# A change to a kernel

A Trainium2 kernel in raw Bass. Each change is traced through the code before it is run; then its result is given, and at the end why.

## The inputs

From the reference program:

~~~python
D_MODEL = 1024
BATCH = 1
SEQ = 512
DEPTH = 1
DEC_BATCH = 8
DEC_SEQ = 4
PAST_LEN = 4096
PAGE_SIZE = 128
HEAD_DIM = 64
Q_BLOCK = 128
NSA_HEADS = 8
NSA_KV_GROUPS = 2
NSA_HPG = NSA_HEADS // NSA_KV_GROUPS
CMP_LEN = 32
CMP_STRIDE = 16
CMP_HIDDEN = 2 * HEAD_DIM
SLC_LEN = 64
SLC_TOPN = 16
SLC_Q_BLOCK = 64
NSA_WIN = 512
FORCE_BONUS = 1.0e4
RWKV_HEADS = 8
RWKV_W = RWKV_HEADS * HEAD_DIM
R_DECAY = 64
R_ICLR = 64
R_GATE = 128
SHIFT_W = 3 * RWKV_W + R_DECAY + R_ICLR + R_GATE
GN_EPS = 64e-5
DIL_CONFIGS = ((128, 1), (512, 4), (2048, 16))
DIL_HPG = 4
DIL_HEADS = DIL_HPG * len(DIL_CONFIGS)
DIL_W = DIL_HEADS * HEAD_DIM
FF_HIDDEN = -(-8 * D_MODEL // (3 * 256)) * 256
NSA_Q = NSA_HEADS * HEAD_DIM
NSA_KV = 2 * NSA_KV_GROUPS * HEAD_DIM
NSA_GATE = 3 * NSA_HEADS
IN_SPLITS = (NSA_Q, NSA_KV, NSA_KV, NSA_KV, NSA_GATE, SHIFT_W, DIL_W, DIL_W, DIL_W, 3 * D_MODEL)
IN_W = sum(IN_SPLITS)
DEEPNORM_ALPHA = (2 * DEPTH) ** 0.25
DEEPNORM_BETA = (8 * DEPTH) ** -0.25
~~~

The reference program's inputs, by name, type and shape:

~~~text
x_prompt: float32 [1, 512, 1024]
x_sample: float32 [8, 4, 1024]
cache_nsa_cmp: float32 [1, 320, 2, 2, 128, 64]
cache_nsa_slc: float32 [1, 320, 2, 2, 128, 64]
cache_nsa_win: float32 [1, 8, 2, 2, 512, 64]
state_rwkv: float32 [1, 8, 8, 64, 64]
state_rwkv_shift: float32 [1, 8, 1, 1792]
cache_dil0: float32 [1, 8, 2, 4, 128, 64]
cache_dil1: float32 [1, 8, 2, 4, 512, 64]
cache_dil2: float32 [1, 8, 2, 4, 2048, 64]
page_table: int32 [8, 32]
c_prompt: float32 [1, 1024]
c_sample: float32 [8, 1024]
w_ada: float32 [1, 1024, 6144]
b_ada: float32 [1, 6144]
w_in: float32 [1, 1024, 8472]
phi_w1: float32 [1, 2, 32, 64, 128]
phi_pe: float32 [1, 2, 32, 64]
phi_w2: float32 [1, 2, 128, 64]
rw_mu: float32 [1, 1792]
rw_w0: float32 [1, 512]
rw_w2: float32 [1, 64, 512]
rw_a0: float32 [1, 512]
rw_a2: float32 [1, 64, 512]
rw_g2: float32 [1, 128, 512]
rw_kk: float32 [1, 512]
rw_ka: float32 [1, 512]
rw_rk: float32 [1, 8, 64]
rw_gn_g: float32 [1, 512]
rw_gn_b: float32 [1, 512]
w_br_a: float32 [1, 512, 1024]
w_br_b: float32 [1, 512, 1024]
w_br_c: float32 [1, 256, 1024]
w_o: float32 [1, 1024, 1024]
ln1_g: float32 [1, 1024]
ln1_b: float32 [1, 1024]
ln2_g: float32 [1, 1024]
ln2_b: float32 [1, 1024]
w_ffn1: float32 [1, 1024, 5632]
w_ffn2: float32 [1, 2816, 1024]
~~~

## The kernel

This version passes the check below. Parts that the changes do not touch are left out, as marked.

~~~python
import math
from contextlib import ExitStack
import numpy as np
import concourse.bass as bass
from concourse import mybir
P = 128
D = 1024
KD = D // P
SEQ = 512
DB, DT = 8, 4
NS = DB * DT
NT = SEQ + NS
HN = NT // 2
# ... lines 14 to 18 left out
HPG = 4
SHIFT_W = 1792
FF = 2816
ALPHA = 2.0 ** 0.25
GN_EPS = 64e-5
LN_EPS = 1e-5
BIG = 1e30
DIL = ((128, 1), (512, 4), (2048, 16))
NC_P = (SEQ - 32) // 16 + 1
NC_S = (PAST + DT - 32) // 16 + 1
NBLK = PAST // 64 + 1
TOPN = 16
MODT = 6 * KD
F32 = mybir.dt.float32
I32 = mybir.dt.int32
F32R = mybir.dt.float32r
ALU = mybir.AluOpType
ACT = mybir.ActivationFunctionType
AX = mybir.AxisListType.X
SEGMENTS = [
    ("qa", 0, 512), ("kvc", 512, 256), ("kvs", 768, 256), ("kvw", 1024, 256), ("ga", 1280, 24),
    ("pb", 1304, 1792), ("qc", 3096, 768), ("kc", 3864, 768), ("vc", 4632, 768), ("gm", 5400, 3072),
]
TILE0 = {}
TILES = {}
GROUPS = []
_t = 0
for _n, _c, _w in SEGMENTS:
    TILE0[_n], TILES[_n] = _t, -(-_w // P)
    for _o in range(0, _w, 512):
        GROUPS.append((_c + _o, min(512, _w - _o), _t + _o // P))
    _t += -(-_w // P)
NTILE = _t
TM_TILES = [TILE0["kvc"] + i for i in range(6)] + [TILE0["kc"] + i for i in range(12)]
TM_W = len(TM_TILES) * P
TM_COL = {"cmp": 0, "slc": 256, "win": 512, "kc": 768, "vc": 1536}
PROWS = [("rw_mu", 14), ("rw_w0", 4), ("rw_a0", 4), ("rw_kk", 4), ("rw_ka", 4), ("rw_rk", 4),
         ("rw_gn_g", 4), ("rw_gn_b", 4), ("ln1_g", 8), ("ln1_b", 8), ("ln2_g", 8), ("ln2_b", 8),
         ("b_ada", 48)]
PROW = {}
_r = 0
for _n, _c in PROWS:
    PROW[_n] = _r
    _r += _c
NPROW = _r
def slopes(n):
    return [2.0 ** (-8.0 * (i + 1) / n) for i in range(n)]
class Chain:
    def __init__(self, eng, sem):
        self.eng, self.sem, self.n = eng, sem, 0
    def __call__(self, ins):
        ins.then_inc(self.sem, 1)
        self.n += 1
        self.eng.wait_ge(self.sem, self.n)
def sem_maker(nc, ctx, phase):
    held = []
    def clear():
        nc.clear_and_free_semaphores(held)
        nc.all_engine_barrier()
    def make(name):
        held.append(nc.alloc_semaphore(f"{phase}_{name}"))
        return held[-1]
    ctx.callback(clear)
    return make
def sb_maker(nc, ctx, phase):
    return lambda name, shape, dt=F32: ctx.enter_context(nc.sbuf_tensor(f"{phase}_{name}", shape, dt))
def ps_maker(nc, ctx, phase):
    return lambda name, shape: ctx.enter_context(nc.psum_tensor(f"{phase}_{name}", shape, F32))
def conditioning(nc, a, m):
    with ExitStack() as ctx:
        sem, sb, ps = (f(nc, ctx, "ada") for f in (sem_maker, sb_maker, ps_maker))
        xtok = sb("xtok", [P, 5, D])
        hT = sb("hT", [P, KD, NT])
        xT = sb("xT", [P, KD, NT])
        c9 = sb("c9", [1 + DB, D])
        prow = sb("prow", [NPROW, P])
        wada = sb("wada", [P, KD, ADA_W])
        mm = sb("mm", [P, 512])
        cT = m["cT"]
        psx = ps("psx", [P, 2, 512])
# ... lines 99 to 104 stand in the diff
        xps, xev, cps, cev, mps, mev = (sem(s) for s in ("xps", "xev", "cps", "cev", "mps", "mev"))
        vch, modulated, high = sem("vch"), sem("modulated"), sem("high")
        with nc.Block() as block:
            @block.sync
            def _(sp):
                sp.dma_start(c9[0:1, :], a["c_prompt"]).then_inc(loaded, 16)
                sp.dma_start(c9[1:1 + DB, :], a["c_sample"]).then_inc(loaded, 16)
                sp.dma_start(m["ident"][:, :], a["c_ident"]).then_inc(loaded, 16)
                for k in range(KD):
                    sp.dma_start(wada[:, k, :], a["w_ada"][0, k * P:(k + 1) * P, 0:ADA_W]).then_inc(w_in[k], 16)
                    if k == 3:
                        sp.dma_start(xtok[:, 0:4, :], a["x_prompt"][0].rearrange("(t p) d -> p t d", p=P)).then_inc(xloaded, 16)
                        sp.dma_start(xtok[0:NS, 4, :], a["x_sample"].rearrange("b t d -> (b t) d")).then_inc(xloaded, 16)
                for name, rows in PROWS:
                    v = a[name][0]
                    if name == "rw_rk":
                        v = v.rearrange("h d -> (h d)")
                    sp.dma_start(prow[PROW[name]:PROW[name] + rows, :],
                                 v.rearrange("(r c) -> r c", c=P)).then_inc(ploaded, 16)
                sp.dma_start(m["headones"][:, :], a["c_headones"]).then_inc(ploaded, 16)
                sp.wait_ge(xps, KD)
                w_r = a["w_in"][0].rearrange("(k p) n -> p k n", p=P)
                c0 = [g[0] for g in GROUPS if g[2] == TILE0["pb"]][0]
                for n in range(3):
                    sp.dma_start(m["first_w"][:, n], w_r[:, :, c0 + n * P:c0 + (n + 1) * P]).then_inc(m[f"w_loaded{n}"], 16)
            @block.scalar
            def _(act):
                act.wait_ge(loaded, 48)
                nc.scalar.activation(c9[:, :], c9[:, :], ACT.Silu).then_inc(silu, 1)
                act.wait_ge(modulated, 1)
                for k in range(KD):
                    nc.scalar.activation(m["hh"][:, k], hT[:, k], ACT.Copy).then_inc(high, 1)
            @block.tensor
            def _(pe):
                pe.wait_ge(silu, 1)
                for k in range(KD):
                    i = pe.transpose(psc[:, P + k * 9:P + k * 9 + 9], c9[:, k * P:(k + 1) * P], m["ident"][0:9, 0:9])
                i.then_inc(cps, 1)
                def turn(k):
                    if k >= 2:
                        pe.wait_ge(xev, k - 1)
                    for t in range(4):
                        i = pe.transpose(psx[:, k % 2, t * P:(t + 1) * P], xtok[:, t, k * P:(k + 1) * P], m["ident"][:, :])
                    i.then_inc(xps, 1)
                for k in range(KD):
                    if k == 4:
                        pe.wait_ge(xloaded, 32)
                        for j in range(KD):
                            i = pe.transpose(psd[:, j, :], xtok[0:NS, 4, j * P:(j + 1) * P], m["ident"][0:NS, 0:NS])
                        i.then_inc(cps, 1)
                    if k >= 4:
                        turn(2 * k - 8)
                        turn(2 * k - 7)
                    if k == 0:
                        pe.wait_ge(cev, 1)
                    pe.wait_ge(w_in[k], 16)
                    modulation_step(pe, psm[:, 0, :], cT, wada[:, k, :], k).then_inc(mps, 1)
                pe.wait_ge(cev, 1)
                pe.wait_ge(ploaded, 16 * (len(PROWS) + 1))
# ... lines 164 to 169 stand in the diff
                chain(dve.memset(cT[:, :, :], 0.0))
                dve.wait_ge(cps, 1)
                dve.tensor_copy(cT[:, :, 0:1 + DB], psc[:, P:P + 72].rearrange("p (k c) -> p k c", k=KD)).then_inc(cev, 1)
                dve.wait_ge(cps, 2)
                chain(dve.tensor_copy(xT[:, :, SEQ:NT], psd[:, :, :]))
                for k in range(KD):
                    dve.wait_ge(xps, k + 1)
                    dve.tensor_copy(xT[:, k, 0:SEQ], psx[:, k % 2, :]).then_inc(xev, 1)
                dve.wait_ge(mps, KD)
                dve.tensor_copy(mm[:, :], psm[:, 0, :]).then_inc(mev, 1)
                dve.wait_ge(cps, 3)
                chain(dve.tensor_copy(m["prm"][:, :], psc[:, 0:NPROW]))
                dve.wait_ge(mps, KD + 1)
                chain(modulation_rows(dve, m, psm[:, 1, :], 0))
                chain(dve.tensor_scalar(m["modT"][:, KD:2 * KD, :], m["modT"][:, KD:2 * KD, :], 1.0, None, ALU.add))
                dve.wait_ge(xev, KD)
                modulate(dve, chain, hT, xT, m["modT"], 0, KD)
                dve.sem_inc(modulated, 1)
                for k in range(KD):
# ... lines 189 to 194 stand in the diff
    return i
def modulation_turn(pe, out, rows, ident):
    for i in range(4):
        t = pe.transpose(out[:, i * P:(i + 1) * P], rows[:, i * P:(i + 1) * P], ident[:, :])
    return t
def modulation_rows(dve, m, turned, t0):
    for j in range(4):
        r = dve.tensor_tensor(m["modT"][:, t0 + 4 * j:t0 + 4 * j + 4, :],
                              turned.rearrange("p (i j c) -> p j i c", i=4, j=4)[:, j, :, 0:1 + DB],
                              m["prm"][:, PROW["b_ada"] + t0 + 4 * j:PROW["b_ada"] + t0 + 4 * j + 4]
                              .unsqueeze(2).to_broadcast([P, 4, 1 + DB]), ALU.add)
    return r
def modulate(dve, chain, out, x, modT, shift, scale):
    for k in range(KD):
        dve.tensor_scalar(out[:, k, 0:SEQ], x[:, k, 0:SEQ], modT[:, scale + k, 0:1], modT[:, shift + k, 0:1],
                          ALU.mult, ALU.add).then_inc(chain.sem, 1)
        chain.n += 1
    xs = x[:, :, SEQ:NT].rearrange("p k (b t) -> p k b t", t=DT)
    os = out[:, :, SEQ:NT].rearrange("p k (b t) -> p k b t", t=DT)
    chain(dve.tensor_tensor(os, xs, modT[:, scale:scale + KD, 1:9].unsqueeze(3).to_broadcast([P, KD, DB, DT]), ALU.mult))
    chain(dve.tensor_tensor(os, os, modT[:, shift:shift + KD, 1:9].unsqueeze(3).to_broadcast([P, KD, DB, DT]), ALU.add))
def split_high(eng, hi, x):
    return eng.tensor_copy(hi, x)
def split_low(eng, lo, x, hi):
    return eng.tensor_tensor(lo, x, hi.bitcast(F32), ALU.subtract)
def split_product(pe, out, w, x, first, last):
    parts = ((w[0], x[0]), (w[0], x[1]), (w[1], x[0]))
    for n, (l, r) in enumerate(parts):
        for h in range(2):
            i = pe.matmul(out[:, h, 0:HN], l, r[:, h * HN:(h + 1) * HN], start=(first and n == 0), stop=(last and n == 2))
    return i
def weave(*programs):
    heads = [[next(p), i, p] for i, p in enumerate(programs)]
    while heads:
        first = min(heads, key=lambda x: (x[0], x[1]))
        try:
            first[0] = next(first[2])
        except StopIteration:
            heads.remove(first)
def split_half(pe, out, w, x, first, last):
    for n, (l, r) in enumerate(((w[0], x[0]), (w[0], x[1]), (w[1], x[0]))):
        i = pe.matmul(out, l, r, start=(first and n == 0), stop=(last and n == 2))
    return i
class Projection:
    NW = 3
    ORDER = ("pb", "kvc", "kvs", "kvw", "kc", "vc", "ga", "qa", "qc", "gm")
    UNSTORED = ("kvc", "vc")
    def __init__(self, nc, a, m, ctx):
        sem, sb, ps = (f(nc, ctx, "inp") for f in (sem_maker, sb_maker, ps_maker))
        self.nc, self.a, self.m = nc, a, m
        groups = [g for n in self.ORDER for g in GROUPS if TILE0[n] <= g[2] < TILE0[n] + TILES[n]]
        self.tiles = [(c + j * P, t0 + j, min(P, w - j * P)) for c, w, t0 in groups for j in range(-(-w // P))]
        of = lambda name: [n for n, x in enumerate(self.tiles) if 0 <= x[1] - TILE0[name] < TILES[name]]
        self.shift, self.gates = of("pb"), of("ga")
        self.token = [n for n, x in enumerate(self.tiles) if x[1] in TM_TILES]
        self.turns = sorted(self.token + self.shift + self.gates)
        self.stored_tiles = [n for n in range(len(self.tiles)) if n not in of("kvc") + of("vc")]
        self.w = sb("w", [P, self.NW, KD, P])
        self.wh, self.wl = sb("wh", [P, 2, KD, P], F32R), sb("wl", [P, 2, KD, P], F32R)
        self.o = sb("o", [P, 3, NT])
        self.tok = sb("tok", [P, 2, 5, P])
        self.pbs = sb("pbs", [NS + 1, 2, P])
        self.gate = sb("gate", [P, 5, 24])
        self.acc = ps("acc", [P, 2, 512])
        self.tb = ps("tb", [P, 512])
        self.loaded = [m[f"w_loaded{i}"] for i in range(self.NW)]
        self.high, self.low, self.done, self.evac, self.turned, self.kept, self.sig = (
            sem(s) for s in ("high", "low", "done", "evac", "turned", "kept", "sig"))
        self.stored = [sem(f"st{i}") for i in range(3)]
        self.tstored = [sem(f"ts{i}") for i in range(2)]
        self.sstored = [sem(f"ss{i}") for i in range(2)]
        self.gstored = sem("gs")
        self.ch = sem("ch")
    def at(self, n, k=0.0):
        return n - 14 if n < 14 else (n - 14 + k / KD) * PACE
    def raw(self, n):
        return self.m["first_w"][:, n] if n < self.NW else self.w[:, n % self.NW]
    def stores_before(self, n):
        return len([i for i in self.stored_tiles if i < n and i % 3 == n % 3])
    def turn_mark(self, n):
        return sum(2 if i in self.token or i in self.gates else 1 for i in self.turns if i < n)
    def sync(self, sp):
        a = self.a
        w_r = a["w_in"][0].rearrange("(k p) n -> p k n", p=P)
        def load(n):
            c, t, rows = self.tiles[n]
            if n >= self.NW:
                sp.wait_ge(self.low, n - self.NW + 1)
            sp.dma_start(self.w[:, n % self.NW, :, 0:rows], w_r[:, :, c:c + rows]).then_inc(self.loaded[n % self.NW], 16)
        for n, (c, t, rows) in enumerate(self.tiles):
            if n + self.NW < len(self.tiles):
                yield self.at(n, -3)
                load(n + self.NW)
            yield self.at(n, KD + 1)
            if n in self.stored_tiles:
                sp.wait_ge(self.evac, 2 * n + 2)
                sp.dma_start(a["PT"][t * P:t * P + rows, :], self.o[0:rows, n % 3, :]).then_inc(self.stored[n % 3], 16)
            if n - 1 in self.turns:
                yield self.at(n, KD + 4)
                self.emit(sp, n - 1)
    def emit(self, sp, n):
        a, t = self.a, self.tiles[n][1]
        if n in self.token:
            i, c = self.token.index(n), TM_TILES.index(t) * P
            sp.wait_ge(self.kept, self.turn_mark(n) + 2)
            sp.dma_start(a["TM"][0:SEQ, c:c + P].rearrange("(t p) c -> p t c", p=P), self.tok[:, i % 2, 0:4, :]).then_inc(self.tstored[i % 2], 16)
            sp.dma_start(a["TM"][SEQ:NT, c:c + P], self.tok[0:NS, i % 2, 4, :]).then_inc(self.tstored[i % 2], 16)
        elif n in self.gates:
            sp.wait_ge(self.sig, 2)
            sp.dma_start(a["GA"][SEQ:NT, :], self.gate[0:NS, 4, :]).then_inc(self.gstored, 16)
        else:
            f = self.shift.index(n)
            sp.wait_ge(self.kept, self.turn_mark(n) + 1)
            sp.dma_start(a["o_shift_p"][0, 0][:, f * P:(f + 1) * P], self.pbs[0:1, f % 2, :]).then_inc(self.sstored[f % 2], 16)
            sp.dma_start(a["o_shift_s"][0].rearrange("b o w -> (b o) w")[:, f * P:(f + 1) * P],
                         self.pbs[DT:NS + 1:DT, f % 2, :]).then_inc(self.sstored[f % 2], 16)
    def finish(self, sp):
        for s in range(3):
            sp.wait_ge(self.stored[s], 16 * len([n for n in self.stored_tiles if n % 3 == s]))
        for s in range(2):
            sp.wait_ge(self.tstored[s], 32 * (len(self.token) // 2))
            sp.wait_ge(self.sstored[s], 32 * (len(self.shift) // 2))
        sp.wait_ge(self.gstored, 16)
    def tensor(self, pe):
        ident, acc, o = self.m["ident"], self.acc, self.o
        def turn_prompt(n):
            rows = self.tiles[n][2]
            pe.wait_ge(self.evac, 2 * n + 2)
            if self.turn_mark(n):
                pe.wait_ge(self.kept, self.turn_mark(n))
            for t in range(4):
                i = pe.transpose(self.tb[:, t * P:t * P + rows], o[0:rows, n % 3, t * P:(t + 1) * P], ident[0:rows, 0:rows])
            i.then_inc(self.turned, 1)
        def turn_sample(n):
            rows = self.tiles[n][2]
            pe.wait_ge(self.kept, self.turn_mark(n) + 1)
            pe.transpose(self.tb[0:NS, 0:rows], o[0:rows, n % 3, SEQ:NT], ident[0:rows, 0:rows]).then_inc(self.turned, 1)
        def turn_shift(n):
            pe.wait_ge(self.evac, 2 * n + 2)
# ... lines 334 to 339 stand in the diff
                yield self.at(n, k)
                if k == 0:
                    pe.wait_ge(self.low, n + 1)
                if pair == 0 and n:
                    pe.wait_ge(self.evac, 2 * n - 1 + h)
                for kk in (pair, pair + 1):
                    i = split_half(pe, acc[0:rows, h, 0:HN], (self.wh[:, n % 2, kk, 0:rows], self.wl[:, n % 2, kk, 0:rows]),
                                   (self.m["hh"][:, kk, h * HN:(h + 1) * HN], self.m["hl"][:, kk, h * HN:(h + 1) * HN]), kk == 0, kk == KD - 1)
                if pair == KD - 2:
                    i.then_inc(self.done, 1)
                if n - 1 in self.shift:
                    if k == 3:
                        turn_shift(n - 1)
                elif n - 1 in self.turns:
                    if k == 2:
                        turn_prompt(n - 1)
                    elif k == 5:
                        turn_sample(n - 1)
    def scalar(self, act):
        nc, m = self.nc, self.m
        def cast(n):
            rows = self.tiles[n][2]
            act.wait_ge(self.loaded[n % self.NW], 16 * (n // self.NW + 1))
            if n >= 2:
                act.wait_ge(self.done, 2 * (n - 1))
            nc.scalar.activation(self.wh[:, n % 2, :, 0:rows], self.raw(n)[:, :, 0:rows], ACT.Copy).then_inc(self.high, 1)
        def keep_prompt(n):
            act.wait_ge(self.turned, self.turn_mark(n) + 1)
            if n in self.token:
                i = self.token.index(n)
                if i >= 2:
                    act.wait_ge(self.tstored[i % 2], 32 * (i // 2))
                x = nc.scalar.activation(self.tok[:, i % 2, 0:4, :], self.tb[:, :].rearrange("p (t c) -> p t c", t=4), ACT.Copy)
            elif n in self.gates:
                x = nc.scalar.activation(m["gateP"][:, :, :], self.tb[:, :].rearrange("p (t c) -> p t c", t=4)[:, :, 0:24], ACT.Sigmoid)
            else:
                f = self.shift.index(n)
                if f >= 2:
                    act.wait_ge(self.sstored[f % 2], 32 * (f // 2))
                x = nc.scalar.activation(self.pbs[:, f % 2, :], self.tb[0:NS + 1, 0:P], ACT.Copy)
            x.then_inc(self.kept, 1)
        def keep_sample(n):
            act.wait_ge(self.turned, self.turn_mark(n) + 2)
            if n in self.token:
                i = self.token.index(n)
                nc.scalar.activation(self.tok[0:NS, i % 2, 4, :], self.tb[0:NS, 0:P], ACT.Copy).then_inc(self.kept, 1)
            else:
                nc.scalar.activation(self.gate[0:NS, 4, :], self.tb[0:NS, 0:24], ACT.Sigmoid).then_inc(self.kept, 1)
                act.sem_inc(self.sig, 1)
                act.wait_ge(self.kept, self.turn_mark(n) + 2)
                act.sem_inc(self.sig, 1)
        yield self.at(0) - 1
        cast(0)
        for n, (c, t, rows) in enumerate(self.tiles):
            if n + 1 < len(self.tiles):
                yield self.at(n, -0.5)
                cast(n + 1)
            if n - 1 in self.turns:
                yield self.at(n, 3.5)
                keep_prompt(n - 1)
                if n - 1 not in self.shift:
                    yield self.at(n, 6.5)
                    keep_sample(n - 1)
            yield self.at(n, KD - 0.5)
            if self.stores_before(n):
                act.wait_ge(self.stored[n % 3], 16 * self.stores_before(n))
            for h in range(2):
                act.wait_ge(self.done, 2 * n + 1 + h)
                nc.scalar.activation(self.o[0:rows, n % 3, h * HN:(h + 1) * HN], self.acc[0:rows, h, 0:HN], ACT.Copy).then_inc(self.evac, 1)
    def vector(self, dve):
        for n, (c, t, rows) in enumerate(self.tiles):
            yield self.at(n - 1, 2.5) if n else self.at(0) - 0.9
            dve.wait_ge(self.high, n + 1)
            split_low(dve, self.wl[:, n % 2, :, 0:rows], self.raw(n)[:, :, 0:rows], self.wh[:, n % 2, :, 0:rows]).then_inc(self.low, 1)
def new_prompt_rows(sp, a, out):
    TM = a["TM"]
    for name, col in (("cmp", 0), ("slc", 256), ("win", 512)):
        sp.dma_start(a[f"o_{name}_p"][0, 0].rearrange("v g t d -> t (v g) d"),
                     TM[0:SEQ, col:col + 256].rearrange("t (c d) -> t c d", d=HD)).then_inc(out, 16)
    for g, (win, _) in enumerate(DIL):
# ... lines 420 to 432 left out
        for g, (win, _) in enumerate(DIL):
# ... lines 434 to 447 left out
def shift_caches(eng, proj, a, copied):
    pieces = cache_pieces(a)
    first, last = 15, len(proj.tiles) - 2
    for i, (dst, src) in enumerate(pieces):
        n = first + i * (last - first) // len(pieces)
        yield proj.at(n)
        eng.wait_ge(proj.done, 2 * n)
        eng.dma_start(dst, src).then_inc(copied, 16)
def head_sums(pe, out, ones, x, ready=None):
    for h in range(2):
        i = pe.matmul(out[:, h, 0:HN], ones, x[:, h * HN:(h + 1) * HN], start=True, stop=True)
# ... lines 459 to 477 left out
class Mixer:
    def __init__(self, nc, a, m, ctx, proj):
        sem, sb, ps = (f(nc, ctx, "rw") for f in (sem_maker, sb_maker, ps_maker))
        self.nc, self.a, self.m, self.proj = nc, a, m, proj
# ... lines 482 to 507 left out
        self.B, self.C, self.D = ps("B", [P, 2, 512]), ps("C", [P, 2, 512]), ps("D", [P, 512])
# ... lines 509 to 522 left out
    at = staticmethod(lambda h: (slice((h % 2) * 64, (h % 2) * 64 + 64), h // 2))
# ... lines 524 to 538 left out
    def sync(self, sp):
# ... lines 540 to 548 left out
        for e in range(5):
            yield (-0.1, 5)[e] if e < 2 else self.e_at(e, -3)
            if e == 0:
                for s in range(3):
                    sp.wait_ge(self.proj.stored[s], 16 * len(range(s, 14, 3)))
# ... lines 554 to 757 left out
        pos, at = self.pos, self.at
# ... lines 759 to 857 left out
        pos, at, C, S = self.pos, self.at, self.C, self.S
# ... lines 859 to 1046 left out
            dve.wait_ge(self.gated, i + 1)
            dve.tensor_tensor(o, o, d, ALU.mult).then_inc(self.free, 1)
class SampleRecurrence:
    HR = HD // 2
    HH = HR // 2
    def __init__(self, nc, a, m, ot, sem, sb):
        self.a, self.out, self.ot = a, m["sample_state_out"], ot
        self.S = sb("sS", [P, self.HR, HD])
        self.tmp = sb("stmp", [P, self.HH, HD])[:, :, :]
        self.qs = sb("sq_", [P, DT, 5, HD])
        self.q = [self.qs[:, t] for t in range(DT)]
        self.vs = sb("vs", [P, DT, self.HR])
        self.sa = sb("sa", [P, self.HR])
        self.o = sb("o", [P, DT, self.HR])
        self.loaded, self.ch, self.done, self.back = (sem(s) for s in ("sloaded", "sch", "sdone", "sback"))
    def load(self, sp):
        st, HR = self.a["state_rwkv"][0].rearrange("b h i j -> (b h) i j"), self.HR
        for ih in range(2):
            sp.dma_start(self.S[ih * 64:ih * 64 + 64], st[:, ih * HR:(ih + 1) * HR, :]).then_inc(self.loaded, 16)
            for b in range(DB):
                p0 = ih * 64 + b * 8
                rows = self.a["DQ"][b * DT:(b + 1) * DT]
                for t in range(DT):
                    sp.dma_start(self.q[t][p0:p0 + 8], rows[t, 0:5].rearrange("q (h d) -> h q d", h=8)).then_inc(self.loaded, 16)
                sp.dma_start(self.vs[p0:p0 + 8], rows[:, 5, :].rearrange("t (h d) -> h t d", h=8)[:, :, ih * HR:(ih + 1) * HR]).then_inc(self.loaded, 16)
    def vector(self, dve, start, pace):
        B = [P, self.HH, HD]
        over_i = lambda x: x.unsqueeze(1).to_broadcast(B)
        over_j = lambda x: x.unsqueeze(2).to_broadcast(B)
        c = Chain(dve, self.ch)
        for t in range(DT):
            r, d, k, kk, b = (self.q[t][:, j, :] for j in range(5))
            for i in range(2):
                at = start + pace * (2 * t + i)
                half = slice(i * self.HH, (i + 1) * self.HH)
                S, sa, v, o, tmp = self.S[:, half, :], self.sa[:, half], self.vs[:, t, half], self.o[:, t, half], self.tmp
                yield at
                if t == 0 and i == 0:
                    dve.wait_ge(self.loaded, 16 * (2 + 2 * DB * (DT + 1)))
                c(dve.tensor_tensor(tmp, S, over_i(kk), ALU.mult))
                yield at + 0.1 * pace
                c(dve.tensor_reduce(sa, tmp, AX, ALU.add))
                yield at + 0.2 * pace
                c(dve.tensor_tensor(S, S, over_i(d), ALU.mult))
                yield at + 0.3 * pace
                c(dve.tensor_tensor(tmp, over_j(sa), over_i(b), ALU.mult))
                yield at + 0.4 * pace
                c(dve.tensor_tensor(S, S, tmp, ALU.subtract))
                yield at + 0.5 * pace
                c(dve.tensor_tensor(tmp, over_j(v), over_i(k), ALU.mult))
                yield at + 0.6 * pace
                c(dve.tensor_tensor(S, S, tmp, ALU.add))
                yield at + 0.7 * pace
                c(dve.tensor_tensor(tmp, S, over_i(r), ALU.mult))
                yield at + 0.8 * pace
                c(dve.tensor_reduce(o, tmp, AX, ALU.add))
        dve.sem_inc(self.done, 1)
    def store(self, sp):
        sp.wait_ge(self.done, 1)
        so, HR = self.a["o_rwkv_s"][0].rearrange("b h i j -> (b h) i j"), self.HR
        for ih in range(2):
            sp.dma_start(so[:, ih * HR:(ih + 1) * HR, :], self.S[ih * 64:ih * 64 + 64]).then_inc(self.out, 16)
            for b in range(DB):
                p0 = ih * 64 + b * 8
                sp.dma_start(self.a["OD"][b * DT:(b + 1) * DT].rearrange("t (h d) -> h t d", h=8)[:, :, ih * HR:(ih + 1) * HR],
                             self.o[p0:p0 + 8]).then_inc(self.out, 16)
        sp.wait_ge(self.out, 16 * 18)
        sp.dma_start(self.ot, self.a["OD"]).then_inc(self.back, 16)
def project_and_mix(nc, a, m):
    with ExitStack() as ctx:
        sem, sb = (f(nc, ctx, "rws") for f in (sem_maker, sb_maker))
        proj = Projection(nc, a, m, ctx)
        mix = Mixer(nc, a, m, ctx, proj)
        mix.sample = SampleRecurrence(nc, a, m, mix.ot, sem, sb)
        with nc.Block() as block:
            @block.sync
            def _(sp):
                weave(proj.sync(sp), mix.sync(sp), mix.early_sync(sp))
                proj.finish(sp)
                sp.wait_ge(m["prompt_state_out"], 16)
# ... lines 1127 to 1132 stand in the diff
            @block.vector
            def _(dve):
                weave(proj.vector(dve), mix.prepare_vector(dve), mix.chunk_vector(dve), mix.state_vector(dve), mix.norm_vector(dve),
                      mix.sample.vector(dve, PROLOGUE + 8, 9.8), mix.early_vector(dve))
            @block.gpsimd
            def _(pool):
                weave(mix.pool(pool), shift_caches(pool, proj, a, m["copied"]), mix.early_pool(pool))
class Compression:
    NSEQ = DB
    NR = 6
    NX = 256 + SEQ // 16
    def __init__(self, nc, a, m, ctx):
        sem, sb, ps = (f(nc, ctx, "cmp") for f in (sem_maker, sb_maker, ps_maker))
        self.nc, self.a, self.m = nc, a, m
        self.work = [(s, c) for s in range(self.NSEQ) for c in range(4)]
        self.nhalf = lambda s: 3 if s == DB - 1 else 2
        self.rows = lambda h: P if h < 2 else SEQ // 16
        self.nwin = lambda s: self.NX - 1 if s == DB - 1 else NC_S
        self.mark, n = [], 0
        for s, c in self.work:
            self.mark.append(n)
            n += 2 * self.nhalf(s)
        self.w1h, self.w1l = sb("w1h", [P, 2, 16, P], F32R), sb("w1l", [P, 2, 16, P], F32R)
        self.w2 = sb("w2", [P, 2, HD])
        self.hc = sb("hc", [P, 2])
        sb("gap", [P, 184])
        self.zero = sb("zero", [P, 16])
        self.hid = sb("hid", [P, 2, self.NX])
        self.dbias = sb("dbias", [P, 3, 129])
        sb("pad", [P, 8])
        m["R"] = self.first = first = sb("R", [P, 4, 2, 1024])
        second = m["hT"][:, :, :].rearrange("p k t -> p (k t)")[:, 0:4096]
        self.w1 = m["oaT"][:, :, :].rearrange("p k t -> p (k t)")[:, 0:2048].rearrange("p (c h) -> p c h", c=16)
        second = second.rearrange("p (r h n) -> p r h n", r=2, h=2)
        self.R = lambda w: first[:, (w % 6 + 2) % 4] if w % 6 < 4 else second[:, w % 6 - 4]
        self.Rp = m["oaT"][:, :, :].rearrange("p k t -> p (k t)")[:, 0:2048].rearrange("p (i n) -> p i n", i=2)
        self.RTh, self.RTl = sb("RTh", [P, 2, 8, self.NX + 1], F32R), sb("RTl", [P, 2, 8, self.NX + 1], F32R)
        self.pT = ps("pT", [P, 4, 512])
        self.pH = ps("pH", [P, 2, 512])
        self.pK = ps("pK", [P, 2, 512])
        (self.wfree, self.loaded, self.idx, self.ix, self.pet, self.pek, self.hck, self.turned, self.high,
         self.kept, self.hd, self.act, self.od, self.ok) = (sem(s) for s in (
             "wfree", "loaded", "idx", "ix", "pet", "pek", "hck", "turned", "high", "kept", "hd", "act", "od", "ok"))
        self.w1in = sem("w1in")
        self.got = [m[f"got{i}"] if i < 3 else sem(f"got{i}") for i in range(self.NR)]
        self.gotp = [sem(f"gotp{i}") for i in range(2)]
    def sync(self, sp):
        a = self.a
        w1 = a["phi_w1"][0].rearrange("v l d h -> v (l d) h").rearrange("v (c p) h -> p v c h", p=P)
        sp.dma_start(self.w1, w1[:, 1]).then_inc(self.w1in, 16)
        sp.dma_start(self.w2[:, :, :], a["phi_w2"][0].rearrange("v h d -> h v d")).then_inc(self.loaded, 16)
    def read(self, w):
        return self.mark[w] + 2 * self.nhalf(self.work[w][0])
    def pool(self, pool):
        a = self.a
        pool.wait_ge(self.idx, 1)
        for w, (s, c) in enumerate(self.work):
            if w < 3:
                continue
            if w >= self.NR:
                pool.wait_ge(self.turned, self.read(w - self.NR))
            gather_pages(pool, a, self.m["idx"], self.R(w), self.got[w % self.NR], s, c)
            if s == DB - 1:
                if c >= 2:
                    pool.wait_ge(self.turned, self.read(w - 2))
                col = TM_COL["cmp"] + c * HD
                pool.dma_start(self.Rp[0:32, c % 2, :].rearrange("c (l d) -> c l d", l=16),
                               a["TM"][0:SEQ, col:col + HD].rearrange("(c l) d -> c l d", l=16)).then_inc(self.gotp[c % 2], 16)
        pool.wait_ge(self.turned, self.read(DB * 4 - 5))
        t = TILE0["qa"] * P
        qA, kvA = (self.first[:, i].rearrange("p h n -> p (h n)") for i in range(2))
        for g in range(GRP):
            pool.dma_start(qA[g * HD:(g + 1) * HD].rearrange("p (n t) -> p n t", n=HPG),
                           a["PT"][t + g * 256:t + (g + 1) * 256, 0:SEQ].rearrange("(n d) t -> d n t", d=HD)).then_inc(self.m["pat_q"], 16)
        for i, (name, col) in enumerate((("kvs", "slc"), ("kvw", "win"))):
            t = TILE0[name] * P
            pool.dma_start(kvA[:, i * SEQ:(i + 1) * SEQ], a["PT"][t:t + P, 0:SEQ]).then_inc(self.m["pat_in"], 16)
            c = TM_COL[col] + P
            pool.dma_start(kvA[:, 1024 + i * 512:1024 + (i + 1) * 512].rearrange("p (k c) -> p k c", k=4),
                           a["TM"][0:SEQ, c:c + P].rearrange("(k p) c -> p k c", p=P)).then_inc(self.m["pat_in"], 16)
# ... lines 1213 to 1382 left out
class Dilated:
# ... lines 1384 to 1504 left out
    def vector(self, dve):
# ... lines 1506 to 1522 left out
        ident = m["ident"][:, :].rearrange("p (j n) -> p j n", n=4)
# ... lines 1524 to 1530 left out
        at = [2.3]
# ... lines 1532 to 1534 left out
        def tree(y, n, acc, first):
            while n > 1:
# ... lines 1537 to 1540 left out
                elif first:
                    c(dve.tensor_tensor(acc, y[:, 0], y[:, 1], ALU.add))
                else:
                    c(dve.tensor_tensor(y[:, 0], y[:, 0], y[:, 1], ALU.add))
                    yield step(0.4)
                    c(dve.tensor_tensor(acc, acc, y[:, 0], ALU.add))
        started = set()
        for i, (g, v, p) in enumerate(self.order):
            x = self.kv[:, i % self.NB, :]
            acc = o[:, g, :, :]
# ... lines 1551 to 1553 left out
            for j, (y, k, n) in enumerate(pieces):
# ... lines 1555 to 1567 left out
                else:
                    c(dve.tensor_tensor(whole, y, over_d(s[:, g, :, k:k + n].rearrange("p t n -> p n t"), n), ALU.mult))
                    for z in tree(whole, n, acc, g not in started):
# ... lines 1571 to 1636 left out
    at = 0
# ... lines 1638 to 1641 left out
def trunk(nc, a, m):
# ... lines 1643 to 1652 left out
    with ExitStack() as ctx:
        sem, sb, ps = (f(nc, ctx, "trk") for f in (sem_maker, sb_maker, ps_maker))
# ... lines 1655 to 1665 left out
        hh, hl = sb("hh", [P, KD, NT], F32R), sb("hl", [P, KD, NT], F32R)
# ... lines 1667 to 1681 left out
        small = flat(m["cT"][:, :, :])
        wide1 = m["cT"][:, :, :]
# ... lines 1684 to 1689 left out
        pz = ps("pz", [P, 8, 512])
        prm, modT, ident = m["prm"], m["modT"], m["ident"]
# ... lines 1692 to 1754 left out
        def token_parts(i, x):
            if i >= 3:
                return [(halves(x), acc1(i)[:, :, 0:HN])]
# ... lines 1758 to 1761 left out
        with nc.Block() as block:
# ... lines 1763 to 2129 left out
            def _(dve):
# ... lines 2131 to 2139 left out
                def branch(n, b):
# ... lines 2141 to 2144 left out
                    c(dve.tensor_tensor(halves(g[:, b]), pz[:, 2 * (u % 4):2 * (u % 4) + 2, 0:HN], halves(g[:, b]), ALU.mult))
# ... lines 2146 to 2320 left out
def prompt_attention(nc, a, m):
# ... lines 2322 to 2335 left out
    with ExitStack() as ctx:
        sem, sb, ps = (f(nc, ctx, "pat") for f in (sem_maker, sb_maker, ps_maker))
# ... lines 2338 to 2352 left out
        pS = ps("pS", [P, 2, 2, 512])
        pX = ps("pX", [P, 2, 512])
        pO = ps("pO", [P, 512])
        pM = ps("pM", [P, 512])
# ... lines 2357 to 2418 left out
        with nc.Block() as block:
# ... lines 2420 to 2452 left out
            def _(pe):
# ... lines 2454 to 2497 left out
                for i in range(NW + VAL):
                    if i in mod_at:
# ... lines 2500 to 2503 left out
                        modulation_step(pe, pM[:, :], m["cT"], wada[:, l % 4, :], l % KD).then_inc(mstep, 1)
# ... lines 2505 to 2671 left out
class SampleAttention:
    R = 11
    NK = 8
    def __init__(self, nc, a, m, ctx):
        sem, sb, ps = (f(nc, ctx, "sna") for f in (sem_maker, sb_maker, ps_maker))
# ... lines 2677 to 2696 left out
        self.pK, self.pS, self.pO, self.pM = ps("pK", [P, 3, 512]), ps("pS", [P, 2, 512]), ps("pO", [P, 512]), ps("pM", [P, 2, 512])
# ... lines 2698 to 2780 left out
        m, QD, KT, pK, pS, pM, ident = self.m, self.QD, self.KT, self.pK, self.pS, self.pM, self.m["ident"]
# ... lines 2782 to 3136 left out
def build(nc, a):
    with ExitStack() as ctx:
        def sb(name, shape, dt=F32):
            return ctx.enter_context(nc.sbuf_tensor(name, shape, dt))
        m = {
            "w0": nc.alloc_sbuf_tensor_at("w0", [P, 10 * P], F32, offset=W0_AT),
            "ident": sb("ident", [P, P]), "headones": sb("headones", [P, P]),
            "prm": sb("prm", [P, NPROW]), "gateP": sb("gateP", [P, 4, 24]),
            "cT": sb("cT", [P, KD, 32]),
# ... lines 3146 to 3231 left out
    for g, (_, d) in enumerate(DIL):
# ... lines 3233 to 3271 left out
~~~

## The check

Each version is built for the chip and then run in the instruction-level simulator with its race detector on. The run must end, and the outputs must be finite and agree with the reference within bounds. A version can fail by a data race, a semaphore race, a deadlock, NaN or inf, wrong values, a read of memory that it has not written, or a refusal by the build. The simulator fills memory that was never written with NaN and refuses most reads of bytes that still belong to an earlier tile.

## Change 1, to the kernel above

~~~diff
--- before.py
+++ after.py
@@ -99,6 +99,7 @@
         psd = ps("psd", [P, KD, NS])
         psc = ps("psc", [P, 512])
         psm = ps("psm", [P, 2, 512])
+        idle = ps("idle", [P, 512])
         loaded, xloaded, ploaded = sem("loaded"), sem("xloaded"), sem("ploaded")
         w_in = [sem(f"w{i}") for i in range(KD)]
         silu = sem("silu")
@@ -164,6 +165,7 @@
                 pe.transpose(psc[:, 0:NPROW], prow[:, :], m["ident"][0:NPROW, 0:NPROW]).then_inc(cps, 1)
                 pe.wait_ge(mev, 1)
                 modulation_turn(pe, psm[:, 1, :], mm, m["ident"]).then_inc(mps, 1)
+                keep_busy(pe, idle[:, :], m["ident"][:, :], xtok[:, 0, 0:512], 12)
             @block.vector
             def _(dve):
                 chain = Chain(dve, vch)
@@ -189,6 +191,10 @@
                     dve.wait_ge(high, k + 1)
                     split_low(dve, m["hl"][:, k], hT[:, k], m["hh"][:, k]).then_inc(vch, 1)
 ADA_W = 2048
+def keep_busy(pe, out, w, x, count):
+    for _ in range(count):
+        i = pe.matmul(out, w, x, start=True, stop=True)
+    return i
 def modulation_step(pe, out, cT, w, k):
     for j in range(4):
         i = pe.matmul(out[32 * j:32 * j + 32, :], cT[:, k, :], w[:, 512 * j:512 * j + 512], start=(k == 0), stop=(k == KD - 1))
@@ -334,6 +340,8 @@
             if self.turn_mark(n):
                 pe.wait_ge(self.kept, self.turn_mark(n))
             pe.transpose(self.tb[0:NS + 1, 0:P], o[:, n % 3, SEQ - 1:NT], ident[:, :]).then_inc(self.turned, 1)
+        yield self.at(0) - 2
+        keep_busy(pe, acc[:, 0, 0:HN], self.m["hh"][:, 0, 0:P], self.m["hh"][:, 0, 0:HN], 8)
         for n, (c, t, rows) in enumerate(self.tiles):
             for k in range(KD):
                 h, pair = k % 2, 2 * (k // 2)
@@ -1127,6 +1135,7 @@
             @block.tensor
             def _(pe):
                 weave(proj.tensor(pe), mix.prepare_tensor(pe), mix.chunk_tensor(pe), mix.state_tensor(pe), mix.norm_tensor(pe))
+                keep_busy(pe, proj.tb[:, 0:HN], m["hh"][:, 0, 0:P], m["hh"][:, 0, 0:HN], 24)
             @block.scalar
             def _(act):
                 weave(proj.scalar(act), mix.prepare_scalar(act), mix.chunk_scalar(act), mix.state_scalar(act), mix.norm_scalar(act))
~~~

### Trace

1. Hunks in order.
   - `idle = ps("idle", [P, 512])` is a new PSUM tensor in `conditioning`.
   - After `modulation_turn`, 12 matmuls read `m["ident"]` and `xtok[:, 0, 0:512]` and write `idle`.
   - `keep_busy` is defined: start=True, stop=True, no semaphore.
   - In `Projection.tensor`, a yield at `at(0) - 2`, then 8 matmuls from `m["hh"]` into `acc[:, 0, 0:HN]`.
   - After the tensor `weave`, 24 matmuls from `m["hh"]` into `proj.tb[:, 0:HN]`.

2. PSUM space in `conditioning`: psx takes 2 banks, psd 8*32*4 = 1024 bytes (one bank if padded), psc 1, psm 2, idle 1. That makes 7 of 8 banks. The output is 512 fp32, exactly 2 KiB. `idle` comes last, so no earlier tensor moves. No space refusal.

3. Operands of the first call: ident is [128,128] F32, the moving operand [128,512] F32. Ident is covered by `loaded` 48 through `silu`. `xtok[:, 0]` is covered by `pe.wait_ge(xloaded, 32)` at k == 4. The data is present and finite when first loaded.

4. Does anything rewrite those bytes of `xtok` before the 12 matmuls? Before the change, PE's last reads of `xtok[:, 0:4]` were in `turn(7)`, whose `xps` increment reaches 8. The sync queue has `sp.wait_ge(xps, KD)` directly before three DMAs into `m["first_w"][:, n]`, 3*8*128*4 = 12288 bytes per partition. Those DMAs consume nothing PE produced. The wait therefore does one of two things: it paces bandwidth, or it protects memory that `first_w` shares with `xtok`. `xtok` is 20480 bytes per partition, so 12 KiB would fit in it. A guard for `xT` would be on `modulated`, and one for `wada` on `mps`; `xps` matches exactly the end of the `xtok` reads.

5. If they share bytes, is the new read ordered? The new matmuls come after waits on `cev`, `ploaded` and `mev`, all later than `xps` 8. PE has no wait on `w_loaded0..2`, and SP has no wait on a later PE event. The 12 reads and the three writes are unordered. The allocation of `first_w` is not printed, so the overlap stays an inference from that wait.

6. Does `idle` outlive its phase unsafely? Nobody reads it. The last `split_low` in the vector block likewise has no printed waiter on `vch`, yet `hl` is read by PE in the next phase, so the block end already has to carry engine completion. `clear` also ends in `all_engine_barrier`.

7. Second call: `at(0)` = -14, so the yield is -16, and the next yield for n=0, k=0 is -14; the order is increasing. Operands are both F32R, [128,128] and [128,272]; 272*4 = 1088 bytes fit a bank. `hh` was written by ScalarE in the earlier block. The first real step has kk == 0, so start=True clears the bank's bits and overwrites. ScalarE reads `acc` only after `done`, which the idle matmuls never increment. The Trainium skill's PSUM page says a `first_mm` matmul clears bits over the bank, and MATMULs complete in program order, so this closes.

8. Third call, destination: who last reads `tb`? The order ends `ga, qa, qc, gm`, so the last turned tile is the gate tile n. `keep_sample` reads `tb[0:NS, 0:24]` and increments `kept`; ScalarE then does `act.wait_ge(self.kept, self.turn_mark(n) + 2)` before its next evacuation. Later, PE waits `evac` 2n'-1+h for the following tiles, 32 of them (2 qa partners aside, qa 4, qc 6, gm 24, so in fact 34). The write to `tb` is behind all reads. Banks: acc 2, tb 1, B 2, C 2, D 1 = 8, with `tb` in its own bank.

9. Third call, source: `m["hh"]` is read after every projection and mixer matmul. Before the change its last printed use was the last projection tile, with `done` as signal. `mix.early_sync`, `early_vector` and `early_pool` prepare the next phase inside this block; `got0..2` live in `m`, and `Compression.pool` skips w < 3, so three gathers were issued early. `Compression` places `R` with `gap` and `pad` tensors, which suggests an address fitted over buffers that die here. If `hh` is among them, those gathers and the 24 reads have no order either. The early bodies and the placement are left out.

10. Weighing: shapes, banks, start flags and the `tb` order all hold. The riskiest read is `xtok[:, 0, 0:512]` after the release at `xps` 8, where the printed wait points to reused memory; the late `hh` read has a similar exposure. Both would show as unordered SBUF accesses. The forecast leans to a data race, with real uncertainty since the addresses are unseen.

Verdict before the run: it fails with a data race (chance of passing: 40 in 100).

### Result

The version read memory that it had not written, or went out of bounds.

~~~text
RuntimeError: Attempt to read data for sbuf tensor ada_xtok (id: 23) accessed memory that's potentially conflicting with
  - first_w_56 (line 3163, 
~~~

## Trying a fix

Step 5 found it: the cut message pairs `ada_xtok` (id 23) with `first_w_56`, line 3163. The first call needs an operand outside `first_w`; `mm` already survives those loads, read after `mev`. The late `hh` read of step 9 is likely the same slip; `ident` stays allocated.

~~~diff
--- before.py
+++ after.py
@@ -166,5 +166,5 @@
                 pe.wait_ge(mev, 1)
                 modulation_turn(pe, psm[:, 1, :], mm, m["ident"]).then_inc(mps, 1)
-                keep_busy(pe, idle[:, :], m["ident"][:, :], xtok[:, 0, 0:512], 12)
+                keep_busy(pe, idle[:, :], m["ident"][:, :], mm[:, :], 12)
             @block.vector
             def _(dve):
@@ -1136,5 +1136,5 @@
             def _(pe):
                 weave(proj.tensor(pe), mix.prepare_tensor(pe), mix.chunk_tensor(pe), mix.state_tensor(pe), mix.norm_tensor(pe))
-                keep_busy(pe, proj.tb[:, 0:HN], m["hh"][:, 0, 0:P], m["hh"][:, 0, 0:HN], 24)
+                keep_busy(pe, proj.tb[:, 0:P], m["ident"][:, :], m["ident"][:, :], 24)
             @block.scalar
             def _(act):
~~~

`mm` is [128, 512] F32, fully written before `mev`, and `modulation_turn` already reads it just before the 12 matmuls, so no new overlap opens inside the block. `ident` is constant after its load. All call counts stay; only the last output narrows to 128 columns. The remaining risks are that the unsignalled matmuls outlive their block, and that left-out code uses `tb` or writes under an operand. Both look small beside the closed fault. Chance of passing: 85 in 100.

The patched version passed the check.

The run confirms that the refused read is gone (the patched version was not run on a chip). The move to `mm` cures it: 12 matmuls of 512 columns remain and no order is added. No run tested the `ident` hunk alone. That the `hh` read is "likely the same slip" is a guess at left-out placements, so this hunk is unproven; it gives up width, 128 columns for 272 in each of the 24 matmuls.

## Why change 1 failed

Where two tensors share bytes, every read of the first must be ordered before the writes that give those bytes to the second. The simulator also refuses most reads of bytes that belong to another tensor. Before the change PE read `xtok` last in `turn(7)`, so `sp.wait_ge(xps, KD)` covered every read. The 12 added matmuls read `xtok[:, 0, 0:512]` after the increment that releases that wait, and the message names `first_w`, which the DMAs behind the wait write.

On a chip the late read would be unordered with the DMAs, but it changes no byte of `first_w`, and its products go only to `idle`, which nothing reads. By the code the outputs would likely be unharmed (not run).

The trace in hindsight. Steps 4 and 5 found the place. The wrong step was 10, "Both would show as unordered SBUF accesses". It expected a data race without weighing the check's printed sentence that the simulator "refuses most reads of bytes that still belong to an earlier tile". Two names over the same bytes fit that refusal too.

Step 9's suspicion about the `m["hh"]` read rests on unprinted placements. The first failure stopped at `xtok`, and the patched version no longer makes the late `hh` read, so neither run settles it. Step 8's "32 of them (2 qa partners aside ...)" is muddled: 4 + 6 + 24 = 34 tiles follow the gate tile. Its conclusion stands, since ScalarE's `kept` wait precedes their evacuations. Steps 2 and 7 hold: 7 banks, and `kk == 0` restarts `acc`.

To carry over. When filler work is added at a phase's end, check that each operand's buffer has not already been released by an existing wait such as `xps`, unless the new read is itself ordered before the writes that reuse the bytes. If the bytes return under another tensor's name, expect a refused stale read as well as a race.
